# A change to a kernel

A Trainium2 kernel in raw Bass. Each change is traced through the code before it is run; then its result is given, and at the end why.

## The inputs

From the reference program:

~~~python
D_MODEL = 1024
BATCH = 1
SEQ = 512
DEPTH = 2
N_SUB = 3
HALF_STEP = 0.5
D_FF = 2816
CONV_WIDTH = 4
EPS = 1e-6
LRU_WIDTH = D_MODEL
LRU_HEADS = 8
LRU_BLOCK = LRU_WIDTH // LRU_HEADS
LRU_C = 8.0
SSD_WIDTH = D_MODEL
SSD_HEADDIM = 64
SSD_HEADS = SSD_WIDTH // SSD_HEADDIM
SSD_GROUPS = 2
SSD_STATE = 128
SSD_CHUNK = 128
SSD_CONV_DIM = SSD_WIDTH + 2 * SSD_GROUPS * SSD_STATE
HYB_SPLITS = (LRU_WIDTH, 2 * LRU_WIDTH, 2 * LRU_WIDTH + SSD_WIDTH, 2 * LRU_WIDTH + SSD_WIDTH + SSD_CONV_DIM)
HYB_IN = HYB_SPLITS[-1] + SSD_HEADS
HYB_OUT = LRU_WIDTH + SSD_WIDTH
MLSTM_WIDTH = 2 * D_MODEL
MLSTM_HEADS = 4
MLSTM_HEADDIM = MLSTM_WIDTH // MLSTM_HEADS
MLSTM_QKV_BLOCK = 4
MLSTM_CHUNK = 64
N_EVEN = (DEPTH + 1) // 2
N_ODD = DEPTH // 2
DEPTH_2 = 1
HEAD_DIM = 64
ATTN_GROUPS = ((128, 1), (512, 4), (2048, 16))
ATTN_HEADS_PER_GROUP = 4
ATTN_HEADS = ATTN_HEADS_PER_GROUP * len(ATTN_GROUPS)
ATTN_WIDTH = ATTN_HEADS * HEAD_DIM
ATTN_BLOCK = 128
ROPE_THETA = 500000.0
def setup_inputs(seed=0):
    out = dict(first_inputs(seed))
    for name, value in second_inputs(seed + 1).items():
        if name != "x":
            out[name + "_2"] = value
    return out
def setup_inputs(seed=0):
    import zlib
    import numpy as np
    out = dict(_drawn_inputs(seed))
    spreads = {}
    factors = {'lru_ba': 8.0,
     'lru_bx': 8.0,
     'ssd_conv_b': 2.992,
     'ssd_d': 3.202,
     'mlstm_conv_b': 3.139,
     'mlstm_norm_g': 2.741,
     'mlstm_skip': 4.074,
     'norm_mix_post_2': 3.839,
     'norm_ffn_pre_2': 3.513,
     'norm_ffn_post_2': 4.148,
     'iclr_a0_2': 5.989,
     'gn_w_2': 4.386,
     'gn_b_2': 8.0}
    for name, (base, spread) in spreads.items():
        noise = np.random.default_rng([zlib.crc32(name.encode()), seed]).standard_normal(out[name].shape)
        drawn = base * np.exp(spread * noise) if base else spread * noise
        out[name] = __import__('jax').numpy.asarray(drawn.astype(out[name].dtype))
    for name, factor in factors.items():
        out[name] = (out[name] * factor).astype(out[name].dtype)
    return out
~~~

## The kernel

This version passes the check below. Parts that the changes do not touch are left out, as marked.

~~~python
from contextlib import ExitStack, contextmanager
import numpy as np
import concourse.bass as bass
from concourse import mybir
F32 = mybir.dt.float32
F32R = mybir.dt.float32r
I32 = mybir.dt.int32
ALU = mybir.AluOpType
ACT = mybir.ActivationFunctionType
AX_X = mybir.AxisListType.X
P = 128
S = 512
NT = S // P
D = 1024
DC = D // P
FF = 2816
FC = FF // P
RING = 4
SPLIT = 2
KB_MAX = FC // 2
SLOT_BYTES = KB_MAX * P * 4
# ... lines 22 to 26 left out
SSD_H, SSD_P, SSD_G = 16, 64, 2
SSD_PAIRS = SSD_H // SSD_G // 2
XBC = DC + 2 * SSD_G
HYB = DC + XBC + 2 * DC
CONV = 4
ML_H = 4
MLC = 2 * D // P
HC = MLC // ML_H
# ... lines 35 to 51 left out
    at, out = 0, {}
# ... lines 53 to 58 left out
        self.sem, self.base = sem, 0
    def __call__(self, n):
        return self.base + n
class Chain:
    def __init__(self, eng, count, start=0):
        self.eng, self.count, self.n, self.start = eng, count, 0, start
    def __call__(self, ins):
        self.n += 1
        ins.then_inc(self.count.sem, 1)
        self.eng.wait_ge(self.count.sem, self.count(self.start + self.n))
@contextmanager
def stage(K):
    K.stage_sems = []
    yield
    K.nc.clear_and_free_semaphores(K.stage_sems)
    K.stage_sems = None
# ... lines 75 to 78 left out
    K = Core()
    K.nc, K.dram, K.ctx = nc, dram, ctx
    K.top = [nc.sbuf_base]
    def at(name, shape, dtype, offset):
        return nc.alloc_sbuf_tensor_at(name, shape, dtype, offset=offset)
    def sb(name, shape, dtype=F32):
        n = int(np.prod(shape[1:])) * 4
        K.top[0] = (K.top[0] + 31) // 32 * 32
        t = at(name, shape, dtype, K.top[0])
        K.top[0] += n
        return t
    K.at, K.sb = at, sb
    K.stage_sems = None
    def sem(name):
        if K.stage_sems is None:
            return ctx.enter_context(nc.semaphore(name))
        K.stage_sems.append(nc.alloc_semaphore(name=name))
        return K.stage_sems[-1]
    K.sem = sem
    K.count = lambda name: Count(K.sem(name))
    K.cols_at, ncols = column_map()
    K.x = sb("residual", [P, DC, S])
    K.h_at = (K.top[0] + 31) // 32 * 32
    K.h_hi = sb("h_hi", [P, DC, S], F32R)
    K.h_lo_at = (K.top[0] + 31) // 32 * 32
    K.h_lo = sb("h_lo", [P, DC, S], F32R)
    K.w_raw_at = (K.top[0] + 31) // 32 * 32
    K.w_raw = sb("w_raw", [P, RING, KB_MAX * P])
    K.w_hi_at = (K.top[0] + 31) // 32 * 32
    K.w_hi = sb("w_hi", [P, SPLIT, KB_MAX * P], F32R)
    K.w_lo_at = (K.top[0] + 31) // 32 * 32
    K.w_lo = sb("w_lo", [P, SPLIT, KB_MAX * P], F32R)
    K.cols = sb("cols", [P, ncols])
    K.consts = sb("consts", [P, NCONST])
    K.mods = sb("mods", [P, 192])
    K.gain = sb("gain", [P, DC])
    K.coef = sb("coef", [P, DC])
    K.c_act = sb("c_act", [P, 16])
    K.arena = (K.top[0] + 31) // 32 * 32
    K.ident = K.consts[:, 0:P]
    K.ones = K.consts[:, P:2 * P]
    K.causal = K.consts[:, 2 * P:3 * P]
    K.ps = [nc.alloc_psum_tensor(f"bank{i}", [P, S], F32) for i in range(8)]
    K.w_loaded = [K.sem(f"w_loaded{i}") for i in range(RING)]
    K.hi_done = K.count("w_hi_done")
    K.lo_done = K.count("w_lo_done")
    K.tile_mm = K.count("tile_mm")
    K.bank_free = K.count("bank_free")
    K.ada_loaded, K.ada_base = [K.sem(f"ada_loaded{i}") for i in range(2)], 0
    K.ada_step, K.ada_mm, K.ada_out = K.count("ada_step"), K.count("ada_mm"), K.count("ada_out")
    K.sq_done, K.sq_added = K.count("sq_done"), K.count("sq_added")
    K.rms_sum, K.rms_step, K.rms_root, K.rms_diag, K.rms_row = (K.count("rms_" + n) for n in ("sum", "step", "root", "diag", "row"))
    K.scaled, K.h_hi_done, K.h_ready, K.x_written = (K.count(n) for n in ("h_scaled", "h_hi_done", "h_ready", "x_written"))
    K.rs, K.pad4 = sb("rms_rs", [P, NT]), sb("rms_pad", [P, NT])
    K.t = at("h_scaled", [P, DC, S], F32, K.h_lo_at)
    K.diag = at("rms_diag", [P, NT, P], F32, K.h_at + 3 * S * 4)
    K.arena = (K.top[0] + 31) // 32 * 32
    K.silu_done, K.gu_hi_done = K.count("silu_done"), K.count("gu_hi_done")
    K.tile0 = 0
# ... lines 138 to 140 left out
def col(K, name, i=0, n=1):
# ... lines 142 to 163 left out
def gemm(K, w, kb, n_tiles, nxt, mm, pe_wait, act_evac=None, dve_evac=None, turn=4, post=None, side=None, head=None, squares=None, fetched=RING, fetch=RING):
# ... lines 165 to 255 left out
        c.base = K.tile0 + PRIMED
class Modulation:
# ... lines 258 to 260 left out
        self.K, self.group, self.c0 = K, group, c0
# ... lines 262 to 274 left out
    def accumulate(self, dve, i, j):
        K, v = self.K, self.K.nc.vector
        for tile in self.STEP[j]:
            slot = self.SLOT[tile]
            dve.wait_ge(K.ada_loaded[slot], 32 * i + (K.ada_base + tile // 2 + 1) * 16)
            for k in range(2):
# ... lines 281 to 285 left out
                else:
                    dve.wait_ge(K.ada_step.sem, K.ada_step(8 * i + n))
                    ins = v.scalar_tensor_tensor(self.acc[:], block, c, self.acc[:], ALU.mult, ALU.add)
# ... lines 289 to 295 left out
        K = self.K
# ... lines 297 to 302 left out
        K = self.K
# ... lines 304 to 307 left out
def first_block(K, first):
    nc, dram = K.nc, K.dram
    loaded, x_loaded = K.sem("inputs_loaded"), K.sem("x_loaded")
    silu_done = K.sem("c_silu_done")
# ... lines 312 to 321 left out
    K.sq_added.base = PRIMED
# ... lines 323 to 386 left out
        c.base = PRIMED
    K.ada_out.base = 1
    squares.advance()
    for c in (K.prod_done, K.conv_step):
        c.base = 2 * PRIMED
class Squares:
    def __init__(self, K, name, base, per=2):
        self.K, self.per = K, per
        self.sq = K.at(f"sq_{name}", [P, 2, S], F32, base)
# ... lines 396 to 405 left out
        K = self.K
# ... lines 407 to 412 left out
        self.K.sq_acc = self.acc
class Rms:
    SUM, ROW = 4, 5
    def __init__(self, K):
        self.K, self.acc = K, K.sq_acc
    def rms_pe(self, pe):
        K, mm = self.K, self.K.nc.tensor.matmul
# ... lines 420 to 426 left out
        K = self.K
# ... lines 428 to 431 left out
        K, v = self.K, self.K.nc.vector
# ... lines 433 to 441 left out
        K = self.K
        for c, n in ((K.rms_sum, 1), (K.rms_step, 2), (K.rms_root, 1), (K.rms_diag, 1), (K.rms_row, 1)):
            c.base += n
class Modulated(Rms):
    def __init__(self, K, gain, scale, shift, gate, half):
        super().__init__(K)
        self.gain, self.scale, self.shift, self.gate, self.half = gain, scale, shift, gate, half
# ... lines 449 to 451 left out
        K = self.K
# ... lines 453 to 456 left out
    def dve(self, dve):
        K, v = self.K, self.K.nc.vector
# ... lines 459 to 462 left out
        def scale(c):
# ... lines 464 to 477 left out
def norm(K, name, src, gain, gate=None, squares=None, store=None):
# ... lines 479 to 481 left out
    with nc.Block() as block:
# ... lines 483 to 506 left out
        def _(dve):
# ... lines 508 to 514 left out
            for c in range(DC):
                dst = K.x if gate is None else t
                ins = v.scalar_tensor_tensor(dst[:, c, :], src[:, c, :], K.gain[:, c:c + 1], K.ps[rms.ROW][:], ALU.mult, ALU.mult)
# ... lines 518 to 529 left out
def swiglu(K, name, w_gu, w_down, nxt, head, ada=None):
# ... lines 531 to 543 left out
    def act_evac(act, i, j, t, mm_done):
# ... lines 545 to 552 left out
    def dve_evac(dve, i, j, t, mm_done):
# ... lines 554 to 569 left out
def project(K, w, kb, tpo, mm, nxt, coef, squares, turn=4, side=None):
# ... lines 571 to 576 left out
    def dve_evac(dve, i, j, t, mm_done):
# ... lines 578 to 582 left out
    def act_evac(act, i, j, t, mm_done):
# ... lines 584 to 587 left out
    gemm(K, w, kb, DC * tpo, nxt, mm, pe_wait, act_evac, dve_evac, turn=turn, side=side, squares=squares)
    free.base += DC
def conv_evacs(K, raw, dst, dst0, o0, weights, bias, n_all, ring=True):
# ... lines 591 to 593 left out
    def act_evac(act, i, j, t, mm_done):
# ... lines 595 to 601 left out
    def dve_evac(dve, i, j, t, mm_done):
# ... lines 603 to 605 left out
        for tap in range(CONV):
            src = raw[:, bass.ds(j % 2 if ring else o, 1), tap:tap + S]
            w = K.cols[:, bass.ds(wa + tap * n_all + o0 + o, 1)]
            if tap == 0:
                ins = nc.vector.tensor_scalar(y, src, w, K.cols[:, bass.ds(ba + o0 + o, 1)], ALU.mult, ALU.add)
            else:
                dve.wait_ge(steps.sem, steps(CONV * o + tap))
                ins = nc.vector.scalar_tensor_tensor(y, src, w, y, ALU.mult, ALU.add)
            ins.then_inc(steps.sem, 1)
    return act_evac, dve_evac
def stream_out(K, w, n, nxt, act_evac, dve_evac=None, post=None, head=None, squares=None, fetched=RING, fetch=RING):
    free = K.bank_free
    def mm(k, j):
        return K.h_hi[:, k, :], K.h_lo[:, k, :], j, k == 0, k == DC - 1
    def pe_wait(pe, i, j, t):
        pe.wait_ge(free.sem, free(t - RING + 1))
    gemm(K, w, DC, n, nxt, mm, pe_wait, act_evac, dve_evac, post=post, head=head, squares=squares,
         fetched=fetched, fetch=fetch)
    free.base += n
def act_out(K, dst, dst0, func):
    def act_evac(act, i, j, t, mm_done):
        act.wait_ge(K.tile_mm.sem, mm_done)
        K.nc.scalar.activation(dst[:, bass.ds(dst0 + t, 1), :], K.ps[j][:, None, :], func).then_inc(K.bank_free.sem, 1)
    return act_evac
# ... lines 630 to 639 stand in the diff
    link(v.tensor_tensor(q, e, e, ALU.mult))
    link(v.tensor_scalar(out, q, 1.0 / (2 * LOG1P_TERMS - 1), None, ALU.mult))
    for n in range(LOG1P_TERMS - 2, 0, -1):
        link(v.scalar_tensor_tensor(out, out, 1.0 / (2 * n + 1), q, ALU.add, ALU.mult))
    link(v.scalar_tensor_tensor(out, out, 1.0, e, ALU.add, ALU.mult))
    link(v.tensor_scalar(q, z, 0.0, None, ALU.max))
    link(v.scalar_tensor_tensor(out, out, 2.0, q, ALU.mult, ALU.add))
def hybrid(K, nxt, head):
    nc, d = K.nc, K.dram
    A = K.arena
    proj = K.at("proj", [P, HYB, S], F32, A)
    B = A + HYB * S * 4
# ... lines 652 to 655 left out
    wax = K.at("lru_wax", [P, 2, 2 * P], F32, B + 27 * 1024)
    dt_raw = K.at("dt_raw", [SSD_H, S], F32, B + 30 * 1024)
    small = K.sem("hyb_small_loaded")
    wax_loaded = [K.sem(f"lru_wax_loaded{i}") for i in range(2)]
    pad_done = K.sem("conv_pad_zeroed")
    dt_mm = K.sem("dt_mm")
    XB, GATE, Z = DC, DC + XBC, DC + XBC + DC
    with nc.Block() as block:
        @block.sync
        def _(sp):
            sp.dma_start(w_dt[:], d["w_dt"]).then_inc(small, 16)
            for j in range(2):
                sp.dma_start(wax[:, j, :], d["lru_wax"][j]).then_inc(wax_loaded[j], 16)
# ... lines 669 to 674 left out
        def _(dve):
            nc.vector.memset(raw[:, :, 0:CONV - 1], 0.0)
            dve.wait_ge(pad_done, 1)
            nc.vector.tensor_tensor(w_dt_lo[:], w_dt[:], w_dt_hi[:].bitcast(F32), ALU.subtract).then_inc(pad_done, 1)
    def dt_product(pe):
        passes = [(w, h, k) for k in range(DC) for w, h in ((w_dt_hi, K.h_hi), (w_dt_hi, K.h_lo), (w_dt_lo, K.h_hi))]
        for n, (w, h, k) in enumerate(passes):
            last = nc.tensor.matmul(K.ps[7][0:SSD_H, :], w[:, k, :], h[:, k, :], start=n == 0, stop=n == len(passes) - 1)
        last.then_inc(dt_mm, 1)
    ae, de = conv_evacs(K, raw, proj, 0, 0, "hyb_conv_w", "hyb_conv_b", DC + XBC)
    stream_out(K, d["w_hyb"][0:DC], DC, (d["w_hyb"][XB:GATE], DC), ae, de, post=dt_product, head=head)
    K.conv_step.base += CONV * DC
    ae, de = conv_evacs(K, raw, proj, XB, XB, "hyb_conv_w", "hyb_conv_b", DC + XBC)
    stream_out(K, d["w_hyb"][XB:GATE], XBC, (d["w_hyb"][GATE:Z], DC), ae, de)
# ... lines 689 to 709 stand in the diff
    with nc.Block() as block:
        @block.sync
        def _(sp):
            with sp.Fori(0, DC // 2 - 1) as i:
                for j in range(2):
                    sp.wait_ge(mm_done.sem, 2 * i + j + 1)
                    sp.dma_start(wax[:, j:j + 1, :], d["lru_wax"][bass.ds(2 * i + j + 2, 1)].rearrange("o p n -> p o n")).then_inc(wax_loaded[j], 16)
        @block.tensor
        def _(pe):
            def head(i, j, first):
                pe.wait_ge(wax_loaded[j], 16 * i + 16)
# ... lines 721 to 723 left out
                nc.tensor.matmul(K.ps[2 * j][:], wax[:, j, 0:P], proj[:, bass.ds(c, 1), :], start=True, stop=True)
                nc.tensor.matmul(K.ps[2 * j + 1][:], wax[:, j, P:2 * P], proj[:, bass.ds(c, 1), :], start=True, stop=True).then_inc(mm_done.sem, 1)
            for j in range(2):
                head(0, j, True)
            with pe.Fori(1, DC // 2) as i:
                for j in range(2):
                    head(i, j, False)
        @block.scalar
# ... lines 732 to 737 stand in the diff
                c = 2 * i + j
                act.wait_ge(mm_done.sem, c + 1)
                nc.scalar.activation(r_all[:, bass.ds(c, 1), :], K.ps[2 * j][:, None, :], ACT.Sigmoid, bias=K.cols[:, bass.ds(ba + c, 1)]).then_inc(sig_done.sem, 1)
                if not first:
                    act.wait_ge(ix_done, c - 1)
                nc.scalar.activation(i_t[:, j, :], K.ps[2 * j + 1][:], ACT.Sigmoid, bias=K.cols[:, bass.ds(bx + c, 1)]).then_inc(sig_done.sem, 1)
            for j in range(2):
                head(0, j, True)
            with act.Fori(1, DC // 2) as i:
                for j in range(2):
                    head(i, j, False)
# ... lines 749 to 761 stand in the diff
            link(nc.vector.tensor_scalar(z, K.cols[:, la:la + DC], -1.0, None, ALU.mult))
            softplus_steps(nc, link, z, out, e, q, exp_of)
            link(nc.vector.tensor_scalar(out, out, -8.0, None, ALU.mult))
            assert link.n == LRU_LAM_STEPS, link.n
            with dve.Fori(0, DC // 2) as i:
                for j in range(2):
# ... lines 768 to 786 stand in the diff
    def sb(name, shape, where=0):
        t = K.at("ssd_" + name, shape, F32, off[where])
        off[where] += (int(np.prod(shape[1:])) * 4 + 31) // 32 * 32
        return t
    acs, wst = sb("acs", [H16, S]), sb("wst", [H16, S], 1)
    toks = sb("toks", [P, 3, NT, H16])
    edec = sb("edec", [P, NT, H16])
    b_tok, cbm = sb("b_tok", [P, SSD_G, S]), sb("cbm", [P, SSD_G, S])
    xs, xdt, xw = ([sb(f"{n}{g}", shape, 2 * g) for g in range(SSD_G)] for n, shape in (("xs", [P, S]), ("xdt", [P, NT, P]), ("xw", [P, NT, P])))
# ... lines 796 to 811 stand in the diff
        return t[:, c * CSTEP:(c + 1) * CSTEP]
# ... lines 813 to 822 stand in the diff
            nc.scalar.activation(edec[:], K.ps[5][:, 0:NT * H16].rearrange("p (c h) -> p c h", c=NT), ACT.Exp).then_inc(prep_done, 1)
        @block.vector
# ... lines 825 to 835 stand in the diff
                ins = v.tensor_tensor_scan(tile(acs, c), K.ones[0:H16, :], tile(z, c), 0.0, ALU.mult, ALU.add)
            link(ins)
            for c in range(NT):
                end = acs[:, (c + 1) * CSTEP - 1:(c + 1) * CSTEP]
                v.tensor_scalar(diag[:, c, :], K.ident[0:H16, 0:H16], end, None, ALU.mult)
                ins = v.tensor_scalar(tile(wst, c), tile(acs, c), end, None, ALU.subtract)
            ins.then_inc(wdone, 1)
            dve.wait_ge(wexp_done, 1)
            v.tensor_tensor(wst[:], wst[:], dt[:], ALU.mult).then_inc(wdone, 1)
            dve.wait_ge(tr_done, 1)
            v.tensor_copy(toks[:], K.ps[0][:, 0:3 * NT * H16].rearrange("p (k c h) -> p k c h", k=3, c=NT))
            dve.wait_ge(cb_done, 1)
            for g in range(SSD_G):
                v.tensor_copy(b_tok[:, g, :], K.ps[1 + g][:])
                v.tensor_tensor(cbm[:, g, :].rearrange("p (c l) -> p c l", c=NT), K.ps[3 + g][:].rearrange("p (c l) -> p c l", c=NT),
# ... lines 851 to 857 stand in the diff
                    nc.tensor.transpose(K.ps[1 + g][:, c * P:(c + 1) * P], tile(bt, c), K.ident)
                    last = nc.tensor.matmul(K.ps[3 + g][:, c * P:(c + 1) * P], tile(bt, c), tile(ct, c), start=True, stop=True)
            last.then_inc(cb_done, 1)
            pe.wait_ge(wdone, 2)
            for k, t in enumerate((acs, dt, wst)):
                for c in range(NT):
                    last = nc.tensor.transpose(K.ps[0][:, (k * NT + c) * H16:(k * NT + c + 1) * H16], tile(t, c), K.ident[0:H16, 0:H16])
            last.then_inc(tr_done, 1)
            nc.tensor.matmul(K.ps[5][:, 0:NT * H16], K.ones[0:H16, :], diag[:], start=True, stop=True).then_inc(cb_done, 1)
    dcol = K.cols_at["ssd_d"][0]
    toks_v = toks[:]
    CD = [proj[:, XB + DC + SSD_G + g, :] for g in range(SSD_G)]
    BC, XT, ST, Y = (0, 1), 2, 2, 3
    ps = [[K.ps[4 * g + n] for n in range(4)] for g in range(SSD_G)]
    STATES = 1 + 2 * (NT - 2)
    groups = range(SSD_G)
    with nc.Block() as block:
        @block.gpsimd
        def _(pool):
            with pool.Fori(0, SSD_PAIRS) as i:
                for g in groups:
                    pool.wait_ge(N["y"][g], i + 1)
                    nc.gpsimd.tensor_copy(xs[g][:, None, :], proj[:, bass.ds(XB + g * SSD_PAIRS + i, 1), :]).then_inc(N["xs"][g], 1)
        @block.tensor
        def _(pe):
            with pe.Fori(0, SSD_PAIRS) as i:
# ... lines 884 to 888 left out
                for g in groups:
                    pe.wait_ge(N["xs"][g], i + 1)
# ... lines 891 to 960 left out
def hybrid_out(K, proj, GATE, nxt):
# ... lines 962 to 965 left out
    B = K.arena + HYB * S * 4
    sq = K.at("hyb_sq", [P, DC, S], F32, B)
    rstd = K.at("hyb_rstd", [P, SSD_G, S], F32, B + DC * S * 4)
    sq_done, sum_done, r_done, root_done, v_done, hi_done = (K.sem(f"hyb_{k}") for k in ("sq", "sum", "r", "root", "v", "hi"))
    per = DC // SSD_G
    ng = K.cols_at["ssd_norm_g"][0]
    with nc.Block() as block:
# ... lines 973 to 991 left out
        def _(dve):
# ... lines 993 to 1004 left out
            dve.wait_ge(root_done, 1)
            for g in range(SSD_G):
                with dve.Fori(per * g, per * (g + 1)) as c:
                    y = proj[:, bass.ds(GATE + DC + c, 1), :]
                    v.scalar_tensor_tensor(y, y, K.cols[:, bass.ds(ng + c, 1)], rstd[:, g:g + 1, :], ALU.mult, ALU.mult).then_inc(v_done, 1)
# ... lines 1010 to 1016 left out
def mlstm(K, nxt, head):
    nc, d = K.nc, K.dram
    A = K.arena
    PAD = S + CONV - 1
    xm = K.at("ml_xm", [P, MLC, PAD], F32, A)
    xc = K.at("ml_xc", [P, MLC, S], F32, A + MLC * PAD * 4)
    B = A + MLC * (PAD + S) * 4
    at = [B]
    def sb(name, shape):
        t = K.at("ml_" + name, shape, F32, at[0])
        at[0] += (int(np.prod(shape[1:])) * 4 + 31) // 32 * 32
        return t
    r_row, m_row = sb("r_row", [ML_H, S]), sb("m_row", [ML_H, S])
    ccol = sb("ccol", [P, NT, ML_H])
    sel = sb("sel", [P, S])
    bd = sb("bd", [P, HC, 3 * P])
    mix = at[0]
    q, k, v, e = (sb(n, [P, HC, S]) for n in "qkve")
    pad_done = K.sem("ml_pad_zeroed")
    with nc.Block() as block:
        @block.vector
# ... lines 1038 to 1048 stand in the diff
    y_done, hi_done = K.count("ml_y"), K.sem("ml_hi_done")
    free = K.bank_free
    def act_evac(act, i, j, t, mm_done):
        act.wait_ge(K.tile_mm.sem, mm_done)
        nc.scalar.activation(sz[:, j % 2, :], K.ps[j][:], ACT.Silu).then_inc(free.sem, 1)
        act.wait_ge(y_done.sem, t + 1)
        nc.scalar.activation(hi[:, bass.ds(t, 1), :], xm[:, bass.ds(t, 1), CONV - 1:], ACT.Copy).then_inc(hi_done, 1)
    def dve_evac(dve, i, j, t, mm_done):
        y = xm[:, bass.ds(t, 1), CONV - 1:]
        dve.wait_ge(free.sem, free(t + 1))
# ... lines 1059 to 1070 stand in the diff
        t = K.at("mlg_" + name, shape, F32, at[0])
        at[0] += (int(np.prod(shape[1:])) * 4 + 31) // 32 * 32
        return t
    qkv = sb("qkv", [P, 2, 3, S])
# ... lines 1075 to 1077 left out
    i_pre, z, lf, e, t2, zero = (sb(n, [ML_H, S]) for n in ("i", "z", "lf", "e", "t2", "zero"))
    silu_done, w_loaded = K.sem("mlg_silu"), [K.sem(f"mlg_w{j}") for j in range(2)]
    qkv_mm, qkv_done, gate_mm, acc_done = (K.count(f"mlg_{n}") for n in ("qkv_mm", "qkv", "gate_mm", "acc"))
    order, abs_done, exp_done, m_done, tr_done = K.count("mlg_order"), K.sem("mlg_abs"), K.sem("mlg_exp"), K.sem("mlg_m"), K.sem("mlg_tr")
    bi, bf = (K.cols[0:ML_H, K.cols_at[n][0]:K.cols_at[n][0] + 1] for n in ("ml_bi", "ml_bf"))
    with nc.Block() as block:
# ... lines 1084 to 1095 left out
        def _(act):
            for c in range(0, MLC, HC):
                nc.scalar.activation(xc[:, c:c + HC, :], xc[:, c:c + HC, :], ACT.Silu).then_inc(silu_done, 1)
# ... lines 1099 to 1103 left out
            act.wait_ge(abs_done, 1)
            nc.scalar.activation(e[:], e[:], ACT.Exp, scale=-1.0).then_inc(exp_done, 1)
# ... lines 1106 to 1108 left out
        def _(pe):
            pe.wait_ge(silu_done, ML_H)
# ... lines 1111 to 1133 left out
            last.then_inc(tr_done, 1)
        @block.vector
        def _(dve):
# ... lines 1137 to 1145 left out
            dve.wait_ge(acc_done.sem, MLC + 1)
            link(v.memset(zero[:], 0.0))
            link(v.tensor_scalar(i_pre[:], acc[0:ML_H, :], bi, None, ALU.add))
            link(v.tensor_copy(z[:], acc[ML_F:ML_F + ML_H, :]))
            link(v.tensor_scalar(z[:], z[:], bf, -1.0, ALU.add, ALU.mult))
            def exp_of():
                v.tensor_copy(t2[:], e[:]).then_inc(abs_done, 1)
                dve.wait_ge(exp_done, 1)
            softplus_steps(nc, link, z[:], lf[:], e[:], t2[:], exp_of)
            link(v.tensor_scalar(lf[:], lf[:], -1.0, None, ALU.mult))
            link(v.tensor_tensor_scan(z[:], lf[:], zero[:], 0.0, ALU.add, ALU.add))
            link(v.tensor_tensor_scan(m_row[:], lf[:], i_pre[:], 0.0, ALU.add, ALU.max))
            link(v.tensor_tensor(r_row[:], z[:], m_row[:], ALU.subtract))
            v.tensor_tensor(e[:], z[:], m_row[:], ALU.add).then_inc(m_done, 1)
# ... lines 1160 to 1175 stand in the diff
        @block.sync
        def _(sp):
            def load(h):
                sp.dma_start(bd[:], d["w_qkv"][bass.ds(HC * h, HC)].rearrange("c p n -> p c n")).then_inc(bd_loaded, 16)
            load(0)
            with sp.Fori(0, ML_H - 1) as h:
                sp.wait_ge(N["v_mm"].sem, h + 1)
                load(h + 1)
# ... lines 1184 to 1200 stand in the diff
                pe.wait_ge(N["xs"].sem, h + 1)
                for t in range(NT):
                    pe.wait_ge(N["q"].sem, 4 * h + t + 1)
                    for c in range(HC):
                        last = mmul(K.ps[t][:, c * P:(c + 1) * P], xs[:, c, t * P:(t + 1) * P], bd[:, c, 2 * P:3 * P], start=True, stop=True)
                last.then_inc(N["v_mm"].sem, 1)
                pe.wait_ge(N["k"].sem, 4 * h + 4)
                pe.wait_ge(N["sel"].sem, 2 * h + 1)
                mmul(K.ps[4][:], K.ones[rows, :], sel[rows, :], start=True, stop=True).then_inc(N["bc"].sem, 1)
                pe.wait_ge(N["sel"].sem, 2 * h + 2)
                mmul(K.ps[5][:], K.ones[rows, :], sel[rows, :], start=True, stop=True).then_inc(N["bc"].sem, 1)
                for sb in range(NT):
                    pe.wait_ge(N["v"].sem, 4 * h + sb + 1)
                    for c in range(HC):
                        last = mmul(K.ps[sb][:, sb * P:], k[:, c, sb * P:(sb + 1) * P], q[:, c, sb * P:], start=c == 0, stop=c == HC - 1)
# ... lines 1216 to 1220 left out
                for c in range(HC):
                    for sb in range(NT):
                        last = mmul(K.ps[c][:, sb * P:], v[:, sb, c * P:(c + 1) * P], e[:, sb, sb * P:], start=sb == 0, stop=sb == NT - 1, skip_group_check=True)
                    last.then_inc(N["num_mm"].sem, 1)
                for c in range(HC):
# ... lines 1226 to 1233 stand in the diff
        def _(act):
            with act.Fori(0, ML_H) as h:
                for c in range(HC):
                    act.wait_ge(N["q_mm"].sem, 4 * h + c + 1)
                    nc.scalar.activation(q[:, c, :], K.ps[c][:], ACT.Copy).then_inc(N["q"].sem, 1)
                for c in range(HC):
                    act.wait_ge(N["k_mm"].sem, 4 * h + c + 1)
                    nc.scalar.activation(k[:, c, :], K.ps[4 + c][:], ACT.Copy, scale=float(HC * P) ** -0.5).then_inc(N["k"].sem, 1)
# ... lines 1242 to 1249 stand in the diff
        def _(dve):
            vv = nc.vector
            with dve.Fori(0, ML_H) as h:
                one = K.consts[rows, bass.ds(h, 1)]
                dve.wait_ge(N["v_mm"].sem, h + 1)
                for t in range(NT):
                    vv.tensor_copy(v[:, t, :], K.ps[t][:]).then_inc(N["v"].sem, 1)
                vv.tensor_scalar(sel[rows, :], r_row[:], one, None, ALU.mult).then_inc(N["sel"].sem, 1)
                dve.wait_ge(N["bc"].sem, 2 * h + 1)
                vv.tensor_scalar(sel[rows, :], m_row[:], one, None, ALU.mult).then_inc(N["sel"].sem, 1)
                for sb in range(NT):
                    vv.tensor_scalar(e[:, sb, sb * P:], K.ps[4][:, sb * P:], ccol[:, sb, bass.ds(h, 1)], 0.0, ALU.subtract, ALU.min).then_inc(N["arg"].sem, 1)
                for sb in range(NT):
                    dve.wait_ge(N["e"].sem, 4 * h + sb + 1)
# ... lines 1264 to 1270 stand in the diff
                vv.tensor_scalar(rec[:], K.ps[6][:], -1.0, None, ALU.mult).then_inc(N["rec"].sem, 1)
                dve.wait_ge(N["rec"].sem, 4 * h + 1)
                vv.tensor_tensor(rec[:], rec[:], K.ps[6][:], ALU.max).then_inc(N["rec"].sem, 1)
                dve.wait_ge(N["rec"].sem, 4 * h + 2)
                dve.wait_ge(N["bc"].sem, 2 * h + 2)
                vv.tensor_tensor(rec[:], rec[:], K.ps[5][:], ALU.max).then_inc(N["rec"].sem, 1)
                dve.wait_ge(N["rec"].sem, 4 * h + 3)
                vv.reciprocal(rec[:], rec[:]).then_inc(N["rec"].sem, 1)
                dve.wait_ge(N["rec"].sem, 4 * h + 4)
                for c in range(HC):
                    dve.wait_ge(N["num_mm"].sem, 4 * h + c + 1)
                    vv.tensor_tensor(h_t[:, c, :], K.ps[c][:], rec[:], ALU.mult).then_inc(N["h"].sem, 1)
# ... lines 1283 to 1304 stand in the diff
    o_hi = K.at("oa_hi", [P, 2, S], F32R, A)
    o_lo = K.at("oa_lo", [P, 2, S], F32R, A + 4096)
    p1 = K.at("attn_proj", [P, 2 + QKV, S], F32, A + 8192)
# ... lines 1308 to 1313 left out
    head = Modulated(K, col(K, "mix_pre", 0, 8), sc1, sh1, gt1, 1.0)
    mu0 = K.cols_at["shift_mu"][0]
    shifted = K.count("shifted")
    for n, (w, n_tiles, raw, dst, o0, nxt) in enumerate((("w_attn", 2 + QKV, raw1, p1, 0, "w_rkv"), ("w_rkv", 3 * DC, raw2, rkv, 2 + QKV, "w_gate2"))):
# ... lines 1318 to 1325 left out
        ae, de = shift_evacs(K, raw, dst, mu0 + o0, shifted)
        stream_out(K, d[w], n_tiles, (d[nxt], DC), ae, de, head=head if n == 0 else None, fetch=RING if n == 0 else RWKV_FETCH)
# ... lines 1328 to 1333 left out
    G = A + 8192 + 4096 + 3 * DC * S * 4
# ... lines 1335 to 1356 left out
    def act_evac(act, i, j, t, mm_done):
        act.wait_ge(merged.sem, 2 * t + 2)
        nc.scalar.activation(K.h_hi[:, bass.ds(t, 1), :], gates[:, bass.ds(t, 1), :], ACT.Copy).then_inc(hi_done, 1)
    def dve_evac(dve, i, j, t, mm_done):
# ... lines 1361 to 1371 left out
    mix = K.at("mix_out", [P, DC, S], F32, G)
# ... lines 1373 to 1378 left out
    head = Modulated(K, col(K, "ffn_pre", 0, 8), sc2, sh2, gt2, 1.0)
# ... lines 1380 to 1386 left out
    for half in range(2):
        def act_evac(act, i, j, t, mm_done):
# ... lines 1389 to 1392 left out
        def dve_evac(dve, i, j, t, mm_done):
# ... lines 1394 to 1407 left out
        def dve_evac2(dve, i, j, t, mm_done):
            if j % 2 == 1:
                o = f[:, bass.ds(2 * i + j // 2, 1), :]
                dve.wait_ge(K.tile_mm.sem, mm_done)
                if half == 0:
                    ins = nc.vector.tensor_copy(o, K.ps[j // 2][:, None, :])
                else:
                    ins = nc.vector.tensor_tensor(o, o, K.ps[j // 2][:, None, :], ALU.add)
# ... lines 1416 to 1426 left out
def shift_evacs(K, raw, dst, mu0, shifted):
    nc, free = K.nc, K.bank_free
    def act_evac(act, i, j, t, mm_done):
# ... lines 1430 to 1432 left out
    def dve_evac(dve, i, j, t, mm_done):
# ... lines 1434 to 1442 left out
def attention(K, p1, o_hi, o_lo, base):
    nc, d = K.nc, K.dram
    at = [base]
    def sb(name, shape, dt=F32):
        t = K.at("at_" + name, shape, dt, at[0])
        at[0] += (int(np.prod(shape[1:])) * 4 + 31) // 32 * 32
        return t
# ... lines 1450 to 1458 left out
    m2, rl = sb("m2", [P, NT]), sb("rl", [P, NT])
# ... lines 1460 to 1494 left out
    N = {n: K.count("ath_" + n) for n in names}
    for g in range(GROUPS):
# ... lines 1497 to 1503 left out
        with nc.Block() as block:
# ... lines 1505 to 1549 left out
            def _(dve):
# ... lines 1551 to 1553 left out
                with dve.Fori(0, 2) as i:
# ... lines 1555 to 1561 left out
                    for hd in range(2):
# ... lines 1563 to 1579 left out
                        for w in range(wide):
                            ins = v.tensor_tensor(sm[:, w], sm[:, w], mxc.to_broadcast([P, NT, P]), ALU.subtract)
# ... lines 1582 to 1593 left out
                        for w in range(wide):
                            ins = v.tensor_tensor(sm[:, w], sm[:, w], rl[:, :, None].to_broadcast([P, NT, P]), ALU.mult)
# ... lines 1596 to 1602 left out
    order2, ln_done, tr_done, e_done, bc_done, fin, hi_done = (K.count("atw_order"), *(K.sem("atw_" + n) for n in ("ln", "tr", "e", "bc", "fin", "hi")))
    rows_done = K.sem("atw_rows")
    with nc.Block() as block:
# ... lines 1606 to 1625 left out
        def _(dve):
# ... lines 1627 to 1631 left out
            for g in range(GROUPS):
# ... lines 1633 to 1636 left out
                ins = v.tensor_copy(dst, src)
# ... lines 1638 to 1658 left out
def rwkv(K, lora, rkv, base):
    nc, d = K.nc, K.dram
    at = [base]
    def sb(name, shape):
        t = K.at("rw_" + name, shape, F32, at[0])
        at[0] += (int(np.prod(shape[1:])) * 4 + 31) // 32 * 32
        return t
# ... lines 1666 to 1679 left out
    G, H = sb("G", [P, NT, HD]), sb("H", [P, NT, HD])
# ... lines 1681 to 1691 left out
    B = [[K.ps[4 * hd + n] for n in range(4)] for hd in range(2)]
# ... lines 1693 to 1700 left out
    N = {n: K.count("rw_" + n) for n in PER}
# ... lines 1702 to 1739 left out
    with nc.Block() as block:
# ... lines 1741 to 1924 left out
        def _(act):
            A = nc.scalar.activation
# ... lines 1927 to 1945 left out
                act.wait_ge(N["exp"].sem, PER["exp"] * i + 1)
# ... lines 1947 to 2179 left out
        K = setup(nc, ctx, dram)
        K.prod_done = K.count("prod_done")
        K.conv_step = K.count("conv_step")
# ... lines 2183 to 2188 left out
        K.stored = K.sem("out_stored")
# ... lines 2190 to 2219 left out
def layout(I):
    I = {k: np.asarray(v) for k, v in I.items()}
    out = {}
    mu = I["shift_mu_2"][0]
# ... lines 2224 to 2249 left out
    gate, x_lru, z, xbc = w_in[:, :D], w_in[:, D:2 * D], w_in[:, 2 * D:3 * D], w_in[:, 3 * D:3 * D + XBC * P]
# ... lines 2251 to 2255 left out
    out["w_xm"], out["w_z"] = tiles_of(up[:, :2 * D], DC), tiles_of(up[:, 2 * D:], DC)
    out["w_mdown"] = tiles_of(I["mlstm_w_down"][0], DC)
# ... lines 2258 to 2317 left out
~~~

## The check

Each version is built for the chip and then run in the instruction-level simulator with its race detector on. The run must end, and the outputs must be finite and agree with the reference within bounds. A version can fail by a data race, a semaphore race, a deadlock, NaN or inf, wrong values, a read of memory that it has not written, or a refusal by the build. The simulator fills memory that was never written with NaN and refuses most reads of bytes that still belong to an earlier tile.

## Change 1, to the kernel above

~~~diff
--- before.py
+++ after.py
@@ -630,10 +630,14 @@
 LOG1P_TERMS = 8
 NEG = -1e30
 def softplus_steps(nc, link, z, out, e, q, exp_of):
+    softplus_abs(nc, link, z, e, q)
+    exp_of()
+    softplus_log(nc, link, z, out, e, q)
+def softplus_abs(nc, link, z, e, q):
+    link(nc.vector.tensor_scalar(q, z, -1.0, None, ALU.mult))
+    link(nc.vector.tensor_tensor(e, z, q, ALU.max))
+def softplus_log(nc, link, z, out, e, q):
     v = nc.vector
-    link(v.tensor_scalar(q, z, -1.0, None, ALU.mult))
-    link(v.tensor_tensor(e, z, q, ALU.max))
-    exp_of()
     link(v.tensor_scalar(q, e, 2.0, None, ALU.add))
     link(v.reciprocal(q, q))
     link(v.tensor_tensor(e, e, q, ALU.mult))
@@ -689,21 +693,25 @@
     K.conv_step.base += CONV * XBC
     stream_out(K, d["w_hyb"][GATE:Z], DC, (d["w_hyb"][Z:HYB], DC), act_out(K, proj, GATE, ACT.Gelu_apprx_tanh))
     stream_out(K, d["w_hyb"][Z:HYB], DC, (d["w_hout"], DC), act_out(K, proj, Z, ACT.Silu))
-    lru(K, proj, GATE, wax, wax_loaded, dt_raw, dt_mm)
-    ssd(K, proj, XB, Z, B, dt_raw)
+    dt = lru(K, proj, XB, GATE, wax, wax_loaded, dt_raw, dt_mm)
+    ssd(K, proj, XB, Z, B, dt)
     hybrid_out(K, proj, GATE, nxt)
-def lru(K, proj, GATE, wax, wax_loaded, dt_raw, dt_mm):
+def lru(K, proj, XB, GATE, wax, wax_loaded, dt_raw, dt_mm):
     nc, d = K.nc, K.dram
     B = K.arena + HYB * S * 4
     r_all = K.at("lru_r", [P, DC, S], F32, B)
     ix = K.at("lru_ix", [P, DC, S], F32, K.h_at)
     m2 = K.at("lru_m2", [P, DC, S], F32, K.h_at + DC * S * 4)
     i_t = K.at("lru_i", [P, 2, S], F32, B + DC * S * 4)
-    lam = K.at("lru_lam", [P, 4, DC], F32, B + 25 * 1024)
+    lam = K.at("lru_lam", [P, 4, DC], F32, B + 26 * 1024)
+    dt = K.at("ssd_dt", [SSD_H, S], F32, B + DC * S * 4)
+    dt_z, dt_e, dt_q = (K.at(f"dt_{n}", [SSD_H, S], F32, B + (DC + 2 + k) * S * 4) for k, n in enumerate("zeq"))
+    assert B + (DC + 5) * S * 4 <= B + 26 * 1024
     mm_done, sig_done, ix_done = K.count("lru_mm"), K.count("lru_sig"), K.sem("lru_ix_done")
     lam_order, lam_abs, lam_exp = K.count("lru_lam_order"), K.sem("lru_lam_abs"), K.sem("lru_lam_exp")
     a_done, q_done, root_done, u_done, h_done = (K.sem(f"lru_{n}") for n in ("a", "q", "root", "u", "h"))
-    dt_out = K.sem("dt_out")
+    dt_out, dt_order, dt_exp = K.sem("dt_out"), K.count("dt_order"), K.sem("dt_exp")
+    dt_bias = K.cols[0:SSD_H, K.cols_at["ssd_dt_bias"][0]:K.cols_at["ssd_dt_bias"][0] + 1]
     la = K.cols_at["lru_lambda"][0]
     ba, bx = K.cols_at["lru_ba"][0], K.cols_at["lru_bx"][0]
     z, e, q, out = (lam[:, k, :] for k in range(4))
@@ -732,6 +740,8 @@
         def _(act):
             act.wait_ge(dt_mm, 1)
             nc.scalar.activation(dt_raw[:], K.ps[7][0:SSD_H, :], ACT.Copy).then_inc(dt_out, 1)
+            act.wait_ge(dt_order.sem, 1 + SOFTPLUS_ABS_STEPS)
+            nc.scalar.activation(dt_e[:], dt_e[:], ACT.Exp, scale=-1.0).then_inc(dt_exp, 1)
             act.wait_ge(lam_abs, 1)
             nc.scalar.activation(e, e, ACT.Exp, scale=-1.0).then_inc(lam_exp, 1)
             def head(i, j, first):
@@ -749,13 +759,19 @@
             act.wait_ge(lam_order.sem, LRU_LAM_STEPS)
             act.wait_ge(ix_done, DC)
             with act.Fori(0, DC) as c:
+                nc.scalar.activation(m2[:, bass.ds(c, 1), :], r_all[:, bass.ds(c, 1), :], ACT.Tanh, scale=lam[:, 3, bass.ds(c, 1)]).then_inc(a_done, 1)
+            with act.Fori(0, DC) as c:
                 nc.scalar.activation(proj[:, bass.ds(c, 1), :], r_all[:, bass.ds(c, 1), :], ACT.Exp, scale=lam[:, 3, bass.ds(c, 1)]).then_inc(a_done, 1)
-                nc.scalar.activation(m2[:, bass.ds(c, 1), :], r_all[:, bass.ds(c, 1), :], ACT.Tanh, scale=lam[:, 3, bass.ds(c, 1)]).then_inc(a_done, 1)
-            act.wait_ge(q_done, 2)
-            nc.scalar.activation(m2[:], m2[:], ACT.Sqrt, scale=-1.0).then_inc(root_done, 1)
+            act.wait_ge(q_done, 2 * DC)
+            for c in range(0, DC, DC // 2):
+                nc.scalar.activation(m2[:, c:c + DC // 2, :], m2[:, c:c + DC // 2, :], ACT.Sqrt, scale=-1.0).then_inc(root_done, 1)
+            nc.scalar.activation(proj[:, XB:XB + XBC, :], proj[:, XB:XB + XBC, :], ACT.Silu)
         @block.vector
         def _(dve):
-            link = Chain(dve, lam_order)
+            link, dt_link = Chain(dve, lam_order), Chain(dve, dt_order)
+            dve.wait_ge(dt_out, 1)
+            dt_link(nc.vector.tensor_scalar(dt_z[:], dt_raw[:], dt_bias, None, ALU.add))
+            softplus_abs(nc, dt_link, dt_z[:], dt_e[:], dt_q[:])
             def exp_of():
                 nc.vector.tensor_copy(q, e).then_inc(lam_abs, 1)
                 dve.wait_ge(lam_exp, 1)
@@ -768,19 +784,28 @@
                     c = 2 * i + j
                     dve.wait_ge(sig_done.sem, 4 * i + 2 * j + 2)
                     nc.vector.tensor_tensor(ix[:, bass.ds(c, 1), :], i_t[:, j:j + 1, :], proj[:, bass.ds(c, 1), :], ALU.mult).then_inc(ix_done, 1)
-            dve.wait_ge(a_done, 2 * DC)
-            nc.vector.tensor_tensor(r_all[:], proj[:, 0:DC, :], proj[:, 0:DC, :], ALU.mult).then_inc(q_done, 1)
-            dve.wait_ge(q_done, 1)
-            nc.vector.scalar_tensor_tensor(m2[:], r_all[:], 1.0, m2[:], ALU.add, ALU.mult).then_inc(q_done, 1)
-            dve.wait_ge(root_done, 1)
-            nc.vector.tensor_tensor(ix[:], ix[:], m2[:], ALU.mult).then_inc(u_done, 1)
-            dve.wait_ge(u_done, 1)
-            for c in range(DC):
-                nc.vector.tensor_tensor_scan(r_all[:, c, :], proj[:, c, :], ix[:, c, :], 0.0, ALU.mult, ALU.add).then_inc(h_done, 1)
-            dve.wait_ge(h_done, DC)
-            nc.vector.tensor_tensor(proj[:, GATE:GATE + DC, :], proj[:, GATE:GATE + DC, :], r_all[:], ALU.mult)
+            dve.wait_ge(dt_exp, 1)
+            softplus_log(nc, dt_link, dt_z[:], dt[:], dt_e[:], dt_q[:])
+            with dve.Fori(0, DC) as c:
+                r_c, a_c, m_c = (t[:, bass.ds(c, 1), :] for t in (r_all, proj, m2))
+                dve.wait_ge(a_done, DC + c + 1)
+                nc.vector.tensor_tensor(r_c, a_c, a_c, ALU.mult).then_inc(q_done, 1)
+                dve.wait_ge(q_done, 2 * c + 1)
+                nc.vector.scalar_tensor_tensor(m_c, r_c, 1.0, m_c, ALU.add, ALU.mult).then_inc(q_done, 1)
+            for n in range(2):
+                half = slice(n * DC // 2, (n + 1) * DC // 2)
+                dve.wait_ge(root_done, n + 1)
+                nc.vector.tensor_tensor(ix[:, half, :], ix[:, half, :], m2[:, half, :], ALU.mult).then_inc(u_done, 1)
+                dve.wait_ge(u_done, n + 1)
+                for c in range(half.start, half.stop):
+                    nc.vector.tensor_tensor_scan(r_all[:, c, :], proj[:, c, :], ix[:, c, :], 0.0, ALU.mult, ALU.add).then_inc(h_done, 1)
+                dve.wait_ge(h_done, half.stop)
+                gate = proj[:, GATE + half.start:GATE + half.stop, :]
+                nc.vector.tensor_tensor(gate, gate, r_all[:, half, :], ALU.mult)
+    return dt
+SOFTPLUS_ABS_STEPS = 2
 LRU_LAM_STEPS = 10 + LOG1P_TERMS
-def ssd(K, proj, XB, Z, B, dt_raw):
+def ssd(K, proj, XB, Z, B, dt):
     nc, d = K.nc, K.dram
     H16 = SSD_H
     off = [B, K.h_at, K.arena]
@@ -796,16 +821,15 @@
     rows = [sb(f"rows{g}", [H16, 2, S], 2 * g) for g in range(SSD_G)]
     arg, eb = [sb(f"arg{g}", [P, 2, S], 2 * g) for g in range(SSD_G)], [sb(f"eb{g}", [P, 2, S], 1) for g in range(SSD_G)]
     state = [sb(f"state{g}", [P, NT - 1, P], 1) for g in range(SSD_G)]
-    dt = sb("dt", [H16, S], 1)
-    e, q, z = sb("e", [H16, S], 1), sb("q", [H16, S], 1), sb("z", [H16, S], 1)
+    z = sb("z", [H16, S], 1)
     diag = sb("diag", [H16, NT, H16], 1)
     aneg = sb("aneg", [H16, 1], 1)
     assert off[0] <= B + 30 * 1024 and off[1] <= K.h_at + 32 * 1024 and off[2] <= K.arena + DC * S * 4
     CSTEP = S // NT
     order = K.count("ssd_order")
-    abs_done, exp_done, silu_done, tr_done, cb_done, prep_done, wexp_done, wdone, diag_done = (
-        K.sem(f"ssd_{n}") for n in ("abs", "exp", "silu", "tr", "cb", "prep", "wexp", "w", "diag"))
-    dtb, alog = (K.cols[0:H16, K.cols_at[n][0]:K.cols_at[n][0] + 1] for n in ("ssd_dt_bias", "ssd_a_log"))
+    exp_done, tr_done, cb_done, prep_done, wexp_done, wdone, diag_done = (
+        K.sem(f"ssd_{n}") for n in ("exp", "tr", "cb", "prep", "wexp", "w", "diag"))
+    alog = K.cols[0:H16, K.cols_at["ssd_a_log"][0]:K.cols_at["ssd_a_log"][0] + 1]
     N = {n: [K.sem(f"ssd_{n}{g}") for g in range(SSD_G)] for n in (
         "rows", "bc", "arg", "eb", "decay", "m", "cd", "xs", "xt", "xdt", "st_mm", "state", "y_mm", "y", "z")}
     def tile(t, c):
@@ -813,10 +837,7 @@
     with nc.Block() as block:
         @block.scalar
         def _(act):
-            nc.scalar.activation(proj[:, XB:XB + XBC, :], proj[:, XB:XB + XBC, :], ACT.Silu).then_inc(silu_done, 1)
             nc.scalar.activation(aneg[:], alog, ACT.Exp).then_inc(exp_done, 1)
-            act.wait_ge(abs_done, 1)
-            nc.scalar.activation(e[:], e[:], ACT.Exp, scale=-1.0).then_inc(exp_done, 1)
             act.wait_ge(wdone, 1)
             nc.scalar.activation(wst[:], wst[:], ACT.Exp, scale=-1.0).then_inc(wexp_done, 1)
             act.wait_ge(cb_done, 2)
@@ -825,11 +846,7 @@
         def _(dve):
             v = nc.vector
             link = Chain(dve, order)
-            def exp_of():
-                v.tensor_copy(q[:], e[:]).then_inc(abs_done, 1)
-                dve.wait_ge(exp_done, 2)
-            link(v.tensor_scalar(z[:], dt_raw[:], dtb, None, ALU.add))
-            softplus_steps(nc, link, z[:], dt[:], e[:], q[:], exp_of)
+            dve.wait_ge(exp_done, 1)
             link(v.tensor_scalar(aneg[:], aneg[:], -1.0, None, ALU.mult))
             link(v.tensor_scalar(z[:], dt[:], aneg[:, 0:1], None, ALU.mult))
             for c in range(NT):
@@ -851,7 +868,6 @@
                                 K.causal[:, None, :].to_broadcast([P, NT, P]), ALU.mult).then_inc(N["y"][g], 1)
         @block.tensor
         def _(pe):
-            pe.wait_ge(silu_done, 1)
             for g in range(SSD_G):
                 bt, ct = proj[:, XB + DC + g, :], proj[:, XB + DC + SSD_G + g, :]
                 for c in range(NT):
@@ -1038,11 +1054,10 @@
         def _(dve):
             nc.vector.memset(xm[:, :, 0:CONV - 1], 0.0).then_inc(pad_done, 1)
     ae, de = conv_evacs(K, xm, xc, 0, 0, "ml_conv_w", "ml_conv_b", MLC, ring=False)
-    stream_out(K, d["w_xm"], MLC, (d["w_z"], DC), ae, de, head=head)
+    stream_out(K, d["w_xm"], MLC, (d["w_z"], DC), ae, de, head=head, fetch=ML_FETCH)
     K.conv_step.base += CONV * MLC
-    head_written = K.sem("mlh_y")
-    ml_gates(K, xm, xc, r_row, m_row, ccol, mix, head_written)
-    ml_heads(K, xm, xc, r_row, m_row, ccol, sel, bd, q, k, v, e, head_written)
+    ml_gates(K, xm, xc, r_row, m_row, ccol, mix)
+    ml_heads(K, xm, xc, r_row, m_row, ccol, sel, bd, q, k, v, e)
     hi = K.at("ml_hi", [P, MLC, S], F32R, A + MLC * PAD * 4)
     lo = K.at("ml_lo", [P, MLC, S], F32R, B)
     sz = K.at("ml_sz", [P, 2, S], F32, B + MLC * S * 4)
@@ -1059,12 +1074,13 @@
         nc.vector.tensor_tensor(y, y, sz[:, j % 2:j % 2 + 1, :], ALU.mult).then_inc(y_done.sem, 1)
         dve.wait_ge(hi_done, t + 1)
         nc.vector.tensor_tensor(lo[:, bass.ds(t, 1), :], y, hi[:, bass.ds(t, 1), :].bitcast(F32), ALU.subtract)
-    stream_out(K, d["w_z"], MLC, (d["w_mdown"], DC), act_evac, dve_evac)
+    stream_out(K, d["w_z"], MLC, (d["w_mdown"], DC), act_evac, dve_evac, fetched=ML_FETCH)
     def mm(kk, j):
         kc = (j % 2) * DC + kk
         return hi[:, kc, :], lo[:, kc, :], j // 2, kc == 0, kc == MLC - 1
     project(K, d["w_mdown"], DC, 2, mm, nxt, lambda o: K.coef[:, bass.ds(o, 1)], Squares(K, "ml", K.h_at))
-def ml_gates(K, xm, xc, r_row, m_row, ccol, base, head_written):
+ML_FETCH = 2
+def ml_gates(K, xm, xc, r_row, m_row, ccol, base):
     nc, d = K.nc, K.dram
     at = [base]
     def sb(name, shape):
@@ -1160,16 +1176,18 @@
             link(v.tensor_tensor(t2[:], z[:], i_pre[:], ALU.subtract))
             assert link.n == ML_GATE_STEPS, link.n
             dve.wait_ge(tr_done, 1)
-            v.tensor_copy(ccol[:], K.ps[0][:, 0:NT * ML_H].rearrange("p (c h) -> p c h", c=NT)).then_inc(head_written, 1)
+            v.tensor_copy(ccol[:], K.ps[0][:, 0:NT * ML_H].rearrange("p (c h) -> p c h", c=NT))
 ML_GATE_STEPS = 17 + LOG1P_TERMS
-def ml_heads(K, xm, xc, r_row, m_row, ccol, sel, bd, q, k, v, e, head_written):
+def ml_heads(K, xm, xc, r_row, m_row, ccol, sel, bd, q, k, v, e):
     nc, d = K.nc, K.dram
     names = ("bd_free", "xs", "q_mm", "k_mm", "q", "k", "v_mm", "v", "sel", "bc", "arg", "e", "s_mm", "s", "den_mm", "rec", "num_mm", "h",
-             "mean_mm", "hc", "sq", "var_mm", "r", "root", "mu")
+             "mean_mm", "hc", "sq", "var_mm", "r", "root", "mu", "normed")
     N = {n: K.count("mlh_" + n) for n in names}
     bd_loaded = K.sem("mlh_bd_loaded")
     gcol, scol = K.cols_at["ml_norm_g"][0], K.cols_at["ml_skip"][0]
-    h_t, sq, xs = q, k, e
+    assert HC * S <= (RING - ML_FETCH) * KB_MAX * P
+    h_t = K.at("mlh_out", [P, HC, S], F32, K.w_raw_at + ML_FETCH * SLOT_BYTES)
+    sq, xs = k, e
     mu = sel
     rows = slice(0, ML_H)
     with nc.Block() as block:
@@ -1184,17 +1202,18 @@
         @block.gpsimd
         def _(pool):
             with pool.Fori(0, ML_H) as h:
-                pool.wait_ge(head_written, 4 * h + 1)
+                pool.wait_ge(N["num_mm"].sem, 4 * h)
                 nc.gpsimd.tensor_copy(xs[:], xm[:, bass.ds(HC * h, HC), CONV - 1:]).then_inc(N["xs"].sem, 1)
         @block.tensor
         def _(pe):
             mmul = nc.tensor.matmul
             with pe.Fori(0, ML_H) as h:
                 pe.wait_ge(bd_loaded, 16 * h + 16)
-                pe.wait_ge(head_written, 4 * h + 1)
+                pe.wait_ge(N["h"].sem, 4 * h)
                 for c in range(HC):
                     last = mmul(K.ps[c][:], bd[:, c, 0:P], xc[:, bass.ds(HC * h + c, 1), :], start=True, stop=True)
                     last.then_inc(N["q_mm"].sem, 1)
+                pe.wait_ge(N["r"].sem, 2 * h)
                 for c in range(HC):
                     last = mmul(K.ps[4 + c][:], bd[:, c, P:2 * P], xc[:, bass.ds(HC * h + c, 1), :], start=True, stop=True)
                     last.then_inc(N["k_mm"].sem, 1)
@@ -1226,8 +1245,8 @@
                     pe.wait_ge(N["h"].sem, 4 * h + c + 1)
                     last = mmul(K.ps[7][:], K.ones, h_t[:, c, :], start=c == 0, stop=c == HC - 1)
                 last.then_inc(N["mean_mm"].sem, 1)
-                pe.wait_ge(N["sq"].sem, h + 1)
                 for c in range(HC):
+                    pe.wait_ge(N["sq"].sem, 4 * h + c + 1)
                     last = mmul(K.ps[4][:], K.ones, sq[:, c, :], start=c == 0, stop=c == HC - 1)
                 last.then_inc(N["var_mm"].sem, 1)
         @block.scalar
@@ -1242,8 +1261,9 @@
                 for sb in range(NT):
                     act.wait_ge(N["arg"].sem, 4 * h + sb + 1)
                     nc.scalar.activation(e[:, sb, sb * P:], e[:, sb, sb * P:], ACT.Exp).then_inc(N["e"].sem, 1)
-                act.wait_ge(N["hc"].sem, h + 1)
-                nc.scalar.activation(sq[:], h_t[:], ACT.Square).then_inc(N["sq"].sem, 1)
+                for c in range(HC):
+                    act.wait_ge(N["hc"].sem, 4 * h + c + 1)
+                    nc.scalar.activation(sq[:, c, :], h_t[:, c, :], ACT.Square).then_inc(N["sq"].sem, 1)
                 act.wait_ge(N["r"].sem, 2 * h + 2)
                 nc.scalar.activation(mu[:], mu[:], ACT.Sqrt).then_inc(N["root"].sem, 1)
         @block.vector
@@ -1264,7 +1284,7 @@
                     blk = e[:, sb, sb * P:(sb + 1) * P]
                     vv.tensor_tensor(blk, blk, K.causal, ALU.mult).then_inc(N["mu"].sem, 1)
                     dve.wait_ge(N["s_mm"].sem, 4 * h + sb + 1)
-                    dve.wait_ge(N["mu"].sem, 7 * h + sb + 1)
+                    dve.wait_ge(N["mu"].sem, 5 * h + sb + 1)
                     vv.tensor_tensor(e[:, sb, sb * P:], e[:, sb, sb * P:], K.ps[sb][:, sb * P:], ALU.mult).then_inc(N["s"].sem, 1)
                 rec = sel
                 dve.wait_ge(N["den_mm"].sem, h + 1)
@@ -1283,22 +1303,20 @@
                 dve.wait_ge(N["mean_mm"].sem, h + 1)
                 dve.wait_ge(N["h"].sem, 4 * h + 4)
                 vv.tensor_scalar(mu[:], K.ps[7][:], 1.0 / (HC * P), None, ALU.mult).then_inc(N["mu"].sem, 1)
-                dve.wait_ge(N["mu"].sem, 7 * h + 5)
-                vv.tensor_tensor(h_t[:], h_t[:], mu[:, None, :].to_broadcast([P, HC, S]), ALU.subtract).then_inc(N["hc"].sem, 1)
+                dve.wait_ge(N["mu"].sem, 5 * h + 5)
+                for c in range(HC):
+                    vv.tensor_tensor(h_t[:, c, :], h_t[:, c, :], mu[:], ALU.subtract).then_inc(N["hc"].sem, 1)
                 dve.wait_ge(N["var_mm"].sem, h + 1)
                 vv.tensor_scalar(mu[:], K.ps[4][:], 1.0 / (HC * P), EPS, ALU.mult, ALU.add).then_inc(N["r"].sem, 1)
                 dve.wait_ge(N["r"].sem, 2 * h + 1)
                 vv.reciprocal(mu[:], mu[:]).then_inc(N["r"].sem, 1)
                 dve.wait_ge(N["root"].sem, h + 1)
-                vv.tensor_tensor(h_t[:], h_t[:], mu[:, None, :].to_broadcast([P, HC, S]), ALU.mult).then_inc(N["mu"].sem, 1)
-                dve.wait_ge(N["mu"].sem, 7 * h + 6)
                 for c in range(HC):
-                    ins = vv.tensor_scalar(h_t[:, c, :], h_t[:, c, :], K.cols[:, bass.ds(gcol + HC * h + c, 1)], None, ALU.mult)
-                ins.then_inc(N["mu"].sem, 1)
-                dve.wait_ge(N["mu"].sem, 7 * h + 7)
+                    vv.scalar_tensor_tensor(h_t[:, c, :], h_t[:, c, :], K.cols[:, bass.ds(gcol + HC * h + c, 1)], mu[:], ALU.mult, ALU.mult).then_inc(N["normed"].sem, 1)
                 for c in range(HC):
+                    dve.wait_ge(N["normed"].sem, 4 * h + c + 1)
                     vv.scalar_tensor_tensor(xm[:, bass.ds(HC * h + c, 1), CONV - 1:], xc[:, bass.ds(HC * h + c, 1), :],
-                                            K.cols[:, bass.ds(scol + HC * h + c, 1)], h_t[:, c:c + 1, :], ALU.mult, ALU.add).then_inc(head_written, 1)
+                                            K.cols[:, bass.ds(scol + HC * h + c, 1)], h_t[:, c:c + 1, :], ALU.mult, ALU.add)
 def second_block(K):
     nc, d = K.nc, K.dram
     A = K.arena
~~~

### Trace

1. Hunks in order.
- `softplus_steps` splits into `softplus_abs` (2 links) and `softplus_log`.
- `lru` gains XB and returns `dt`. `lam` moves to B+26K, and `dt`, `dt_z/e/q`, `dt_order`, `dt_exp` are new.
- lru ACT: dt Exp at the start, Tanh and Exp in separate loops, Sqrt in halves, and a Silu of proj[XB].
- lru DVE: dt steps, a per-c loop, then halves.
- `ssd`: `dt`, `e`, `q` leave its region, and `abs`, `silu` semaphores and their waits go.
- `mlstm`: `ML_FETCH` on two streams; `head_written` goes.
- `ml_heads`: `h_t` moves to w_raw. New waits are on `num_mm`, `h`, `r`; `hc`, `sq` count 4 per head, `mu` 5, and `normed` is new.

2. Softplus counts. The log half has q, reciprocal, e, q, out (5), six loop trips, then three: 14. For lam: 1+2+14+1 = 18 = `10 + LOG1P_TERMS`, so the assert holds. For dt: the add and the abs pair make 3, and ACT waits `1 + SOFTPLUS_ABS_STEPS` = 3. The order of operations is as before.

3. lru space from B, in bytes: r_all 0–16384, i_t 16384–20480, dt_z 20480, dt_e 22528, dt_q 24576–26624. lam starts at 26624 and takes 128, wax starts at 27648 and ends at 29696, and dt_raw starts at 30720. The assert compares 26624 with 26624 and holds. Only `dt` (16384–18432) shares bytes, with i_t.

4. Does `dt` overwrite a live i_t? ACT writes i_t in the head loops. DVE's last `ix` product waited for sig_done 16, so all those writes are done. `out` is first written in `softplus_log`, after `dve.wait_ge(dt_exp, 1)` and four chained links on the same FIFO queue, behind the ix reads. No ACT write to i_t follows. The overlap is ordered.

5. Can the start of lru deadlock? ACT: dt_mm (set by the earlier stream), Copy, dt_out; it then waits dt_order 3. DVE waits dt_out, runs three links, then starts lam and signals lam_abs. ACT does the dt Exp, then waits lam_abs. There is no cycle. dt_e has no DVE access between link 3 and the wait on dt_exp, so the in-place Exp is alone there.

6. The a loop. Tanh gives a_done 1..8, Exp 9..16. DVE at c=0 waits 9, at c=3 waits 12, at c=7 waits 16. At c=0, Exp 0 has finished, so r_all[0] has been read by both activations before `r_c` is overwritten. Exp overwrites proj[c] only after `act.wait_ge(ix_done, DC)`, and ix_done implies sig_done and therefore the matmul reads. q_done: waits 1, 3, ..., 15, final 16. ACT's `2 * DC` = 16 is met by the last m_c.

7. Halves: slice(0,4) and slice(4,8). root_done 1, 2; u_done 1, 2; h_done 4, 8. The ix read after its own engine's write is ordered through ix_done, ACT, root_done. Each gate product waits h_done for its half. Gate is proj 20–28 and the Silu covers 8–20, so they are disjoint, and no lru instruction touches 8–20.

8. Who orders the Silu before ssd's PE, now that `silu_done` is gone? It has no increment; the end of lru's block stands between. The passing kernel's `lo` subtraction in mlstm's `dve_evac` also ends without an increment, and the next gemm's PE reads `lo`. That shows what a block end is relied on for. The Trainium skill does not say more about it, so some doubt stays.

9. Is `dt` intact in ssd? off[0]: acs 0–2048, toks to 2816, edec to 3072, b_tok to 7168, cbm to 11264, xs0 to 13312, xdt0 to 15360, xw0 to 17408, rows0 to 21504. So dt lies under xw0 and rows0. The prep block writes only acs, toks, edec, b_tok and cbm there, all below 11264. dt's printed readers are the z and wst products and the PE transposes, all in prep; the heads use toks. xw and rows belong to the next block. Main-loop lines are partly left out, but printed code gives dt no further use.

10. ssd semaphores: one `exp_done` increment remains, and DVE waits 1 before reading aneg. `z`, read by the scan, is written behind a link. The dtb and e/q names have no printed user left.

11. w_raw: a slot is 11·128·4 = 5632 bytes. h_t takes 4·512·4 = 8192 and slots 2–3 hold 11264. With fetch=2, w_z's first tiles fill slots 0–1 only; fetched=2 tells the z stream. The gemm body is left out, but the rwkv streams already pass `fetch`. Ring phase: 16 tiles is a multiple of 4. h_t is written by DVE (`num_mm` products) before any read.

12. PSUM across heads. Head 1 writes banks 0–3 after h ≥ 4, when all four h products have read them. Banks 4–7 wait r ≥ 2: the bank 4 read is r's first increment, which DVE waited for; bank 5 and 6 reads sit behind the waits on rec, and the bank 7 read behind `mu` 5h+5. For h=3 the waits are 12 and 6, both reachable from head 2. At h=0 both are 0 and pass.

13. SBUF across heads. q: ACT rewrites after q_mm, which the PE completes in program order after s_mm. k (sq): the square waits hc, which lies behind mean_mm and so behind the s matmuls; next head's k write follows k_mm, after the var matmuls. xs is e: the Pool waits num_mm ≥ 4h, so head 1 needs 4, given once every e read by PE is over; DVE writes e again only after v_mm. Pool reads xm of head h+1 while DVE writes head h's rows, so these are disjoint. v is rewritten after v_mm, behind PE's num reads.

14. Does the pipelined next head disturb sel? DVE's next write to sel comes after waiting normed 4h+4. PE's read of sel waits `sel` 2h+1. The ACT sqrt waits r 2h+2, and DVE waits root. bc's matmul read precedes den_mm in PE order.

15. Counts: mu gives 4 block masks plus the mean = 5; the waits 5h+sb+1 and 5h+5 agree. hc and sq: 4h+c+1 both sides. normed: head 0 gives 1..4, head 3 ends at 16. In-place `normed` writes come after var_mm, thus after each square read h_t. The mean matmuls finished before the subtraction. Operands: h_t[:, c, :] and mu are both [P,S] with a [P,1] column, all in SBUF starting at partition 0, legal for the Vector engine.

16. ccol's copy now has no increment; its reader is in the next block, the same case as step 8. Pool at h=0 starts immediately and overwrites e, where ml_gates' buffers lay, also across a block end.

17. Weighing: every count and overlap closes. The riskiest access is h_t in ring slots 2–3, closed by `fetch=ML_FETCH` with `fetched=ML_FETCH`; next is dt under i_t, closed by the sig_done waits and the chained links. The residue is the unseen gemm body and block ends. The forecast is a pass.

Verdict before the run: it passes the check (chance of passing: 84 in 100).

### Result

The version passed the check.

## Why change 1 passed

A near version failed with a data race:

~~~text
RaceCondition: Single-core race (core 0)
READ(lru_r_3690) without proper synchronization with prior op WRITE(lru_r_3690) which is Activation instruction #232, but this READ is only synchronized with Activation instructions through #231.
Prior Instruction I-3812 : ACT Activation out=[dt.float32@lru_r_3690_set:R[Activation_tmp_3810][[4096, 128], [1, 512]]] in=[dt.float32@bank0_set:[[512, 128], [1, 512]], dt.float32@cols_55_set:R[Activation_tmp_3804][[653, 128], [1, 1]], 1, 0] func=ActivationFunctionType.Sigmoid  update:S[lru_sig]++1
[cut]
~~~

From that version to this one:

~~~diff
--- before.py
+++ after.py
@@ -758,7 +758,7 @@
                     head(i, j, False)
             act.wait_ge(lam_order.sem, LRU_LAM_STEPS)
+            act.wait_ge(ix_done, DC)
             with act.Fori(0, DC) as c:
                 nc.scalar.activation(m2[:, bass.ds(c, 1), :], r_all[:, bass.ds(c, 1), :], ACT.Tanh, scale=lam[:, 3, bass.ds(c, 1)]).then_inc(a_done, 1)
-            act.wait_ge(ix_done, DC)
             with act.Fori(0, DC) as c:
                 nc.scalar.activation(proj[:, bass.ds(c, 1), :], r_all[:, bass.ds(c, 1), :], ACT.Exp, scale=lam[:, 3, bass.ds(c, 1)]).then_inc(a_done, 1)
~~~

The tight place is the new Tanh loop. It reads `r_all`, which the Sigmoids on the same engine wrote.

Inside the heads, the last wait is `act.wait_ge(ix_done, c - 1)` at c = 7, so `ix_done` 6. Those six products waited for `sig_done` up to 12, which covers heads 0 to 5. The `r_all` Sigmoids of c = 6 and 7 are not covered.

`act.wait_ge(ix_done, DC)` before the Tanh loop closes this. The eighth product waited for `sig_done` 16, which counts every Sigmoid.

The near version has that wait only between the Tanh and Exp loops. Its message names a READ of `lru_r` against Activation #232, a Sigmoid out of `bank0`, synchronized only through #231. `bank0` means j = 0, so the write is likely that of c = 6. The reader is not named; it is likely the Tanh.

The rule comes from the message: ACT queue order does not order a read after the engine's own write. The VectorE page of the Trainium skill agrees for same-engine read-after-write. It measured DVE cases and a ScalarE accumulator output used as the next op's `scale`, not this ACT tile read.

The kernel before the change had the same wait ahead of its combined Exp and Tanh loop.

The trace in hindsight. The forecast was right. Step 6 came nearest: it uses `act.wait_ge(ix_done, DC)` for the Exp overwrite of `proj` and notes that ix_done implies sig_done. It never asks whether Tanh may read `r_all` after ACT's own Sigmoids, which is the race the near version shows. Step 17 ranks `h_t` and `dt` as the riskiest accesses instead.

The recounted 14 and 18 links, 26624 bytes, 11264 slot bytes and the `mu` count of 5 stand.

Step 11 rests on the left-out gemm body; step 9 partly on left-out main-loop lines; steps 8 and 16 on what a block end orders. The pass settles for the checker the Silu without an increment, the `ccol` copy without one and the ring slots. It settles nothing about the chip.

To carry over. When a ScalarE loop is split or reordered so that another activation reads first, check that a semaphore wait before that first read covers the engine's own last writes of the tile, counting how far the earlier waits reach.
